# Decoder layer with pooling, dilated attention, gated mixing and feed-forward

A Trainium2 kernel in Tile, and a series of changes to it. Each change is traced through the code, then its result is given.

The kernel keeps the activations transposed in `act_t` as a high and a low F32R half, and `gemm` runs three passes over these halves into one PSUM bank. `x_sums` forms each token's mean square with matmuls against `ones`, and `rtok` and `rb_s` carry the resulting scale to the values and to the channel-wise stages. The query, key and value panels are worked through for `g` in (2, 1, 0), while generators advanced by `step` emit the pooling and attention work in between. The gates, the mixing product, the output projection and a squared-ReLU feed-forward follow over the three `CHUNKS`. Tiles rotate through single-slot tags made by `rr`, and the tracked reads and writes of each tile give the waits between engines and DMAs.

## The inputs

The reference program's inputs, by name, type and shape:

~~~text
x_prompt: float32 [1, 1024, 1024]
x_sample: float32 [8, 8, 1024]
state_pool: float32 [1, 8, 15, 512]
cache_kv1: float32 [1, 8, 128, 2, 4, 64]
cache_kv2: float32 [1, 8, 512, 2, 4, 64]
cache_kv3: float32 [1, 8, 2048, 2, 4, 64]
ln1: float32 [1, 1024]
w_in: float32 [1, 1024, 4864]
q_norm: float32 [1, 12, 64]
k_norm: float32 [1, 12, 64]
pool_lin: float32 [1, 4, 128, 128]
pool_scale: float32 [1, 512]
w_pa: float32 [1, 512, 1024]
w_pb: float32 [1, 256, 1024]
w_o: float32 [1, 1024, 1024]
ln2: float32 [1, 1024]
w_up: float32 [1, 1024, 4096]
w_down: float32 [1, 4096, 1024]
~~~

## The kernel

This version passes the check below. Parts that the changes do not touch are left out, as marked.

~~~python
from contextlib import ExitStack
import concourse.bass as bass
import concourse.tile as tile
from concourse import mybir
from concourse._compat import with_exitstack
F32 = mybir.dt.float32
F32R = mybir.dt.float32r
AF = mybir.ActivationFunctionType
ALU = mybir.AluOpType
AX = mybir.AxisListType
PSUM = bass.MemoryType.PSUM
DRAM = bass.MemoryType.DRAM
P = 128
D = 1024
SEQ = 1024
NB, NT = 8, 8
TOK = SEQ + NB * NT
KD = D // P
CH = 384
CHUNKS = ((0, 384), (384, 384), (768, 320))
EPS = 1e-6
NEG = -1.0e30
WIN = (128, 512, 2048)
DIL = (1, 4, 16)
HD = 64
KPC = 4
LOWP = -1500
@with_exitstack
def decoder_step(ctx, tc, i, o):
# ... lines 30 to 33 left out
    def pool(name, bufs=1, **kw):
        return ctx.enter_context(tc.tile_pool(name=name, bufs=bufs, **kw))
    turn = {}
    def rr(p, shape, dt, name, tag, bufs):
        n = turn[p, tag] = turn.get((p, tag), -1) + 1
        return p.tile(shape, dt, name=name, tag=f"{tag}.{n % bufs}", bufs=1)
    cp = pool("const")
    cst = cp.tile([P, i["consts"].shape[1]], F32, name="cst")
    cols = cp.tile([P, i["cols"].shape[1]], F32, name="cols")
    off = [0]
    def take(n):
        r = cst[:, off[0]:off[0] + n]
        off[0] += n
        return r
    ident, m1, m3, halves, hmask, icnt, ms0, ms1, hsel, bsel = (take(n) for n in (128, 256, 128, 64, 1, 15, 136, 136, 4, 4))
    ln1, ln2, pscale, wqc = cols[:, 0:8], cols[:, 8:16], cols[:, 16:20], cols[:, 20:26]
    ones = cp.tile([P, P], F32, name="ones")
    mhalf = cp.tile([P, 8], F32, name="mhalf")
    wqs = cp.tile([P, 6], F32, name="wqs")
    xms = cp.tile([P, 9], F32, name="xms")
    rtok = cp.tile([P, 9], F32, name="rtok")
    xeps = cp.tile([P, 9], F32, name="xeps")
    v_.memset(ones, 1.0)
    v_.memset(mhalf, -0.5)
    act_t = [cp.tile([P, KD, TOK], F32R, name=f"act{hl}") for hl in range(2)]
    act = [[t[:, k, :] for k in range(KD)] for t in act_t]
    wp = pool("w")
    throttle = []
    def split(dst_hi, dst_lo, src):
        ins = s_.activation(dst_hi, src, AF.Copy)
        v_.tensor_tensor(dst_lo, src, dst_hi.bitcast(F32), op=ALU.subtract)
        return ins
    def panel(src, name, between=None):
        n = src.shape[1]
        wt = rr(wp, [P, 2, 2048], F32R, name=f"w_{name}", tag="w", bufs=3)
        for a in range(0, n, 512):
            raw = rr(wp, [P, 512], F32, name=f"raw_{name}_{a}", tag="raw", bufs=4)
            dma(raw, src[:, a:a + 512])
            if between is not None:
                between(a // 512)
            ins = split(wt[:, 0, a:a + 512], wt[:, 1, a:a + 512], raw)
        throttle.append(ins)
        return wt
    def by_k(wt, kb=KD):
        return wt.rearrange("p s (k n) -> p s k n", k=kb)
    PASSES = ((0, 0), (0, 1), (1, 0))
    def gemm(out, n_k, lhs, rhs, half=None):
        for p, (a, b) in enumerate(PASSES):
            for k in range(n_k):
                t_.matmul(out, lhs(a, k), rhs(b, k),
                          start=(p == 0 and k == 0), stop=(p == 2 and k == n_k - 1))
                if half is not None and p == 1 and k == n_k // 2 - 1:
                    half()
    dp = pool("dram", space=DRAM)
    qkv_d = [None] + [[dp.tile([512, 768], F32, name=f"qkv_d{g}_{h}") for h in range(2)] for g in (1, 2)]
    o_d = [None, [dp.tile([512, 264], F32, name=f"o_d1_{h}") for h in range(2)], dp.tile([SEQ, 264], F32, name="o_d2")]
    amix_d = [dp.tile([P, 4, 2, CH], F32, name=f"amix_d{c}") for c in range(3)]
    attn_d = [dp.tile([P, 2, 2, CH], F32, name=f"attn_d{c}") for c in range(3)]
    mix_d = [[dp.tile([P, 2, 6 - 4 * j, CH], F32, name=f"mix_d{c}_{j}") for j in range(2)] for c in range(3)]
    rb_d = dp.tile([P, TOK], F32, name="rb_d")
    new_d = [dp.tile([NT, NB, 768], F32, name=f"new_d{g}") for g in range(3)]
    so_d = [dp.tile([NT, NB, 4, 66], F32, name=f"so_d{g}") for g in range(2)]
    acc_p = pool("acc", space=PSUM)
    BANK = {"q": 0, "k": 1, "v": 2}
    spare = [0]
    def bank(kind, name):
        return acc_p.tile([P, 512], F32, name=name, tag=f"acc.{BANK[kind]}", bufs=1)
    def short(name):
        spare[0] = (spare[0] + 1) % 5
        if spare[0] == 4:
            return acc_p.tile([P, 512], F32, name=name, tag="acc.3", bufs=1)
        return ps.tile([P, 512], F32, name=name, tag=f"t.{spare[0]}", bufs=1)
    def short4(name):
        return short(name).rearrange("p (a b) -> p a b", a=4)
    def acc_tile(name, tag="acc", bufs=4):
        return rr(acc_p, [P, 512], F32, name, tag, bufs)
    def bcast(r, n, pool_sb, pool_ps, tag):
        dg = pool_sb.tile([P, 3, P], F32, name=f"dg_{tag}", tag="dg")
        for b in range(3):
            m = min(P, n - b * P)
            v_.tensor_scalar(dg[:m, b, :m], ident[:m, :m], r[:m, b:b + 1], None, op0=ALU.mult)
        rb = pool_ps.tile([P, CH], F32, name=f"rb_{tag}", tag="rb")
        for b in range(3):
            m = min(P, n - b * P)
            t_.matmul(rb[:, b * P:b * P + m], ones[:m], dg[:m, b, :m], start=True, stop=True)
        return rb
    dma(cols, i["cols"])
# ... lines 121 to 123 left out
    sp1 = psm.enter_context(tc.tile_pool(name="smp1", bufs=1, side="right", reuse_waits="tile"))
    xp = pa.enter_context(tc.tile_pool(name="pooling", bufs=1, side="right", reuse_waits="tile"))
    xq = px.enter_context(tc.tile_pool(name="xp", bufs=1, reuse_waits="tile"))
    ps = px.enter_context(tc.tile_pool(name="ps_a", bufs=1, space=PSUM))
    rb_s = xp.tile([P, TOK], F32, name="rb_s")
    xs = {}
    def load_x(c, j):
        c0, n = CHUNKS[c]
        x = rr(xq, [P, 2, CH], F32, name=f"xs{c}_{j}", tag="xs", bufs=8)
        dma(x[:, :, :n], i["xT"][:, 2 * j:2 * j + 2, c0:c0 + n])
        for k in range(2):
            xs[c, 2 * j + k] = x[:, k, :n]
    def split_x(c, k):
        c0, n = CHUNKS[c]
        hi, lo = (act[s][k][:, c0:c0 + n] for s in range(2))
        s_.activation(hi, xs[c, k], AF.Copy, scale=ln1[:, k:k + 1])
        v_.scalar_tensor_tensor(lo, xs[c, k], ln1[:, k:k + 1], hi.bitcast(F32), op0=ALU.mult, op1=ALU.subtract)
    def first(j):
        load_x(0, j)
        split_x(0, 2 * j)
        split_x(0, 2 * j + 1)
    L = 15 + SEQ
    LS = L + NB * 23
    exts = {}
    def pool_input(ja, wt, c, hooks=(None, None)):
        c0, n = CHUNKS[c]
        pts = []
        for m in range(2):
            pt = acc_tile(f"a{2 * ja + m}_{c}")
            gemm(pt[:, :n], KD, lambda s, k: wt[:, s, k, m * P:(m + 1) * P], lambda s, k: act[s][k][:, c0:c0 + n])
            pts.append(pt)
        return pts
    def pool_evac(ja, c, pts):
        c0, n = CHUNKS[c]
        for m in range(2):
            ext = exts[2 * ja + m]
            npr = min(n, SEQ - c0)
            s_.copy(ext[:, 15 + c0:15 + c0 + npr], pts[m][:, :npr])
            if npr < n:
                s_.copy(ext[:, L:].rearrange("p (b t) -> p b t", b=NB)[:, :, 15:],
                        pts[m][:, npr:n].rearrange("p (t b) -> p b t", b=NB))
    def open_ext(g):
        exts[g] = rr(xp, [P, LS], F32, name=f"ext{g}", tag="ext", bufs=4)
        v_.memset(exts[g][:, :15], 0.0)
        dma(exts[g][:, L:].rearrange("p (b t) -> p b t", b=NB)[:, :, :15], i["stateT"][g])
    wt = by_k(panel(i["w_in"][0], "a0", first))
    dma(cst, i["consts"])
    lin = xp.tile([P, 4, P], F32, name="lin")
    dma(lin, i["lin"])
    v_.tensor_scalar(wqs, wqc, HD ** -0.5, None, op0=ALU.mult)
    open_ext(0)
    open_ext(1)
    def x_sums(c):
        n = CHUNKS[c][1]
        rt = [rr(ps, [P, 1], F32, name=f"rt{c}_{b}", tag="rt", bufs=3) for b in range(3)]
        for k in range(KD):
            for b in range(3):
                w = min(P, n - b * P)
                t_.matmul(rt[b][:w], xs[c, k][:, b * P:b * P + w], ones[:, :1], start=(k == 0), stop=(k == KD - 1))
        for b in range(3):
            w = min(P, n - b * P)
            col = slice(3 * c + b, 3 * c + b + 1)
            v_.tensor_scalar(xms[:w, col], rt[b][:w], 1.0 / D, EPS, op0=ALU.mult, op1=ALU.add)
            g_.tensor_tensor(rtok[:w, col], xms[:w, col], mhalf[:w, :1], op=ALU.pow)
            v_.tensor_scalar(xeps[:w, col], xms[:w, col], EPS, None, op0=ALU.mult)
    def x_scale(c):
        c0, n = CHUNKS[c]
        rb = bcast(rtok[:, 3 * c:3 * c + 3], n, xq, ps, f"x{c}")
        s_.copy(rb_s[:, c0:c0 + n], rb[:, :n])
    for c, (c0, n) in enumerate(CHUNKS):
        if c < 2:
            for j in range(4):
                load_x(c + 1, j)
        pool_evac(0, c, pool_input(0, wt, c))
        for k in range(KD):
            s_.activation(xs[c, k], xs[c, k], AF.Square)
        if c < 2:
            for k in range(KD):
                split_x(c + 1, k)
        if c:
            x_sums(c - 1)
    w1 = by_k(panel(i["w_in"][1], "a1"))
# ... lines 206 to 217 left out
    def pooling(g):
# ... lines 219 to 231 left out
        fx = xp.tile([P, 15], F32, name=f"fx{g}", tag="fx")
# ... lines 233 to 238 left out
    def pool_branch():
        for g in range(4):
            dp_, ds_ = pooling(g)
            yield
            for c, (c0, n) in enumerate(CHUNKS):
                yield
                pl = short(f"pl{g}_{c}")
                npr = min(n, SEQ - c0)
                t_.matmul(pl[:, :npr], lin[:, g, :], dp_[:, c0:c0 + npr], start=True, stop=True)
                if npr < n:
                    t_.matmul(pl[:, npr:n].rearrange("p (t b) -> p t b", b=NB), lin[:, g, :], ds_, start=True, stop=True)
                st = rr(amp, [P, 2, CH], F32R, name=f"am{g}_{c}", tag="am", bufs=2)
                s_.activation(st[:, 0, :n], pl[:, :n], AF.Copy, scale=pscale[:, g:g + 1])
                v_.scalar_tensor_tensor(st[:, 1, :n], pl[:, :n], pscale[:, g:g + 1], st[:, 0, :n].bitcast(F32),
                                        op0=ALU.mult, op1=ALU.subtract)
                dma_st(amix_d[c][:, g, :, :n], st[:, :, :n].bitcast(F32))
    ap1 = pb.enter_context(tc.tile_pool(name="att1", bufs=1, reuse_waits="tile"))
    ps = pb.enter_context(tc.tile_pool(name="ps_b", bufs=1, space=PSUM, reuse_waits="tile"))
    amp = pam.enter_context(tc.tile_pool(name="amix", bufs=1, reuse_waits="tile"))
    osm = sp1.tile([P, 3, 4, 66], F32, name="osm")
    active, waiting, cool = [], [], [0]
    done, primed = set(), set()
    def start(gen, tag, now=False, first=False):
        def run():
            yield from gen
            done.add(tag)
        if now:
            r = run()
            next(r)
            active.append(r)
        else:
            waiting.insert(0 if first else len(waiting), run())
    def step():
        for r in list(active):
            if next(r, True):
                active.remove(r)
        cool[0] -= 1
        for r in waiting[:2]:
            if r not in primed:
                primed.add(r)
                next(r)
        if waiting and cool[0] <= 0:
            r = waiting.pop(0)
            if not next(r, True):
                active.append(r)
            cool[0] = 2
    def qkv_block(g, wts, blk, name, sample):
        n = NB * NT if sample else P
        cols_ = slice(blk * P, blk * P + n)
        qkv = rr(ap1, [P, 768], F32, name=f"qkv{name}", tag="qkv", bufs=2)
        vt = qkv[:n, 512:]
        if g == 0 and not sample:
            vt = rr(ap, [P, 256], F32, name=f"v{name}", tag="v0", bufs=3)
        for j in range(3):
            pt = bank("qkv"[j], f"p{'qkv'[j]}{name}")
            wt = by_k(wts[j])
            gemm(pt[:n, :256], KD, lambda s, k: act[s][k][:, cols_], lambda s, k: wt[:, s, k, :])
            if j < 2:
                ms = rr(ap1, [P, 4], F32, name=f"ms{name}_{j}", tag="ms", bufs=4)
                r = rr(ap1, [P, 4], F32, name=f"mr{name}_{j}", tag="mr", bufs=4)
                for h in range(4):
                    s_.activation(qkv[:n, j * 256 + h * HD:j * 256 + (h + 1) * HD], pt[:n, h * HD:(h + 1) * HD], AF.Square,
                                  accum_out=ms[:n, h:h + 1])
                v_.tensor_scalar(ms[:n], ms[:n], 1.0 / HD, xeps[:n, blk:blk + 1], op0=ALU.mult, op1=ALU.add)
                g_.tensor_tensor(r[:n], ms[:n], mhalf[:n, :4], op=ALU.pow)
                for h in range(4):
                    hs = slice(h * HD, (h + 1) * HD)
                    if j == 0:
                        s_.activation(qkv[:n, hs], pt[:n, hs], AF.Copy, scale=r[:n, h:h + 1])
                    else:
                        v_.scalar_tensor_tensor(qkv[:n, 256 + h * HD:256 + (h + 1) * HD], pt[:n, hs], r[:n, h:h + 1],
                                                wrow[:n, hs], op0=ALU.mult, op1=ALU.mult)
            else:
                s_.activation(vt, pt[:n, :256], AF.Copy, scale=rtok[:n, blk:blk + 1])
            step()
        return qkv, vt
    def transposed(g, src, name, k_only=False, n=P, tag="qkT"):
        tp = short4(f"tq{name}")
        for j in range(2 if k_only else 0, 4):
            t_.transpose(tp[:, j, :n], src[:n, j * P:(j + 1) * P], ident[:n, :n])
        qkT = rr(ap, [P, 4, P], F32, name=f"qkT{name}", tag=tag, bufs=2)
        for j in range(0 if k_only else 2):
            s_.activation(qkT[:, j, :n], tp[:, j, :n], AF.Copy, scale=wqs[:, 2 * g + j:2 * g + j + 1])
        v_.tensor_copy(qkT[:, 2:, :n], tp[:, 2:, :n])
        return qkT
    def attention(g, keys, qT, name, local):
        st = rr(ap, [P, 8], F32, name=f"st{name}", tag="st", bufs=6)
        nk = len(keys)
        mask = m3 if g == 2 else (m1 if nk == 2 else m1[:, P:])
        W = nk * P
        sc = [short(f"s{name}_{e}").rearrange("p (a b) -> p a b", a=2) for e in range(2)]
        for hp in range(2):
            for j, (kT, _) in enumerate(keys):
                for e in range(2):
                    rows = slice(e * HD, (e + 1) * HD)
                    t_.matmul(sc[e][:, hp, j * P:(j + 1) * P], qT[rows, hp, :], kT[rows, 2 + hp, :], start=True, stop=True)
        done.add(name)
        sms = []
        for e in range(2):
            sm = rr(ap, [P, 2, 256], F32, name=f"sm{name}_{e}", tag="sm", bufs=3)
            sms.append(sm)
            v_.tensor_tensor(sm[:, :, :W], sc[e][:, :, :W], mask.unsqueeze(1).to_broadcast([P, 2, W]), op=ALU.add)
            v_.tensor_reduce(st[:, e:4:2], sm[:, :, :W], axis=AX.X, op=ALU.max, negate=True)
            for hp in range(2):
                h = 2 * hp + e
                s_.activation(sm[:, hp, :W], sm[:, hp, :W], AF.Exp, bias=st[:, h:h + 1],
                              accum_out=st[:, 4 + h:5 + h])
        yield
        yield
        pTs = []
        for e in range(2):
            tp = short4(f"tp{name}_{e}")
            for hp in range(2):
                for j in range(nk):
                    t_.transpose(tp[:, hp * nk + j, :], sms[e][:, hp, j * P:(j + 1) * P], ident)
            pT = rr(ap, [P, 4, P], F32, name=f"pT{name}_{e}", tag="pT", bufs=3)
            pTs.append(pT)
            s_.copy(pT[:, :2 * nk, :], tp[:, :2 * nk, :])
            yield
        po = short(f"po{name}")[:, :256]
        for e in range(2):
            for hp in range(2):
                h = 2 * hp + e
                for j, (_, vr) in enumerate(keys):
                    t_.matmul(po[:, h * HD:(h + 1) * HD], pTs[e][:, hp * nk + j, :], vr[:, h * HD:(h + 1) * HD],
                              start=(j == 0), stop=(j == nk - 1))
        if local:
            out = rr(ap, [P, 264], F32, name=f"oc{name}", tag="oc0", bufs=2)
        else:
            out = rr(ap, [P, 264], F32, name=f"oc{name}", tag="oc", bufs=1)
        s_.copy(out[:, :256], po)
        v_.tensor_copy(out[:, 256:], st)
        return out
    def weights(nm, den, name):
        mm = rr(ap, [P, 4], F32, name=f"cm{name}", tag="cm", bufs=2)
        e = rr(ap, [P, 3, 4], F32, name=f"ce{name}", tag="ce", bufs=2)
        w = rr(ap, [P, 3, 4], F32, name=f"cw{name}", tag="cw", bufs=2)
        v_.tensor_reduce(mm, nm.rearrange("p g h -> p h g"), axis=AX.X, op=ALU.min)
        v_.tensor_tensor(e, mm.unsqueeze(1).to_broadcast([P, 3, 4]), nm, op=ALU.subtract)
        s_.activation(e, e, AF.Exp)
        v_.tensor_tensor(w, e, den, op=ALU.mult)
        v_.tensor_reduce(mm, w.rearrange("p g h -> p h g"), axis=AX.X, op=ALU.add)
        v_.reciprocal(mm, mm)
        v_.tensor_tensor(e, e, mm.unsqueeze(1).to_broadcast([P, 3, 4]), op=ALU.mult)
        return e
    def weigh(oc, e):
        for g in range(3):
            v_.tensor_tensor(oc[g], oc[g], e[:, g, :].unsqueeze(2).to_broadcast([P, 4, HD]), op=ALU.mult)
        v_.tensor_tensor(oc[0], oc[0], oc[1], op=ALU.add)
        v_.tensor_tensor(oc[0], oc[0], oc[2], op=ALU.add)
    def store_attn(tp, n, t0, name):
        st = ap.tile([P, 2, 2, P], F32R, name=f"at{name}", tag="at")
        split_ps(st[:, :, 0, :n], st[:, :, 1, :n], tp)
        c = t0 // CH
        dma_st(attn_d[c][:, :, :, t0 - c * CH:t0 - c * CH + n], st[:, :, :, :n].bitcast(F32))
    def split_ps(hi, lo, src):
        s_.activation(hi, src, AF.Copy)
        v_.tensor_tensor(lo, src, hi.bitcast(F32), op=ALU.subtract)
    def load_block(g, r, h, name):
        ld = rr(ap, [P, 512], F32, name=f"ld{name}", tag="ld", bufs=2)
        lv = rr(ap, [P, 256], F32, name=f"lv{name}", tag="ldv", bufs=4)
        if g == 1:
            src = qkv_d[1][h].rearrange("(l r) c -> r l c", r=4)[r]
            dma(ld, src[:, :512])
            dma(lv, src[:, 512:])
        else:
            for q in range(2):
                src = qkv_d[2][q].rearrange("(n r) c -> r n c", r=8)[r]
                dma(ld[64 * q:64 * q + 64], src[:, :512])
                dma(lv[64 * q:64 * q + 64], src[:, 512:])
        return ld, lv
    def strided_attention(g, r, h=0):
        name = f"g{g}r{r}h{h}"
        blocks = ([load_block(g, r, 0, name + "p")] if h else []) + [load_block(g, r, h, name)]
        yield
        keys = []
        for j, (ld, lv) in enumerate(blocks):
            own = j == len(blocks) - 1
            qkT = transposed(g, ld, name if own else name + "p", not own)
            keys.append((qkT, lv))
        yield
        oc = yield from attention(g, keys, qkT, name, False)
        if g == 1:
            dst = o_d[1][h].rearrange("(l r) c -> r l c", r=4)[r]
        else:
            dst = o_d[2].rearrange("(n r) c -> r n c", r=8)[r]
        dma_st(dst, oc)
    prev0 = {}
    def local_attention(b, qkv, vt):
        name = f"g0b{b}"
        yield
        yield
        while b > 1 and f"g0b{b - 1}" not in done:
            yield
        qkT = transposed(0, qkv, name, tag="qkT0")
        prev0[b] = (qkT, vt)
        start(local_rest(b), (0, b), first=True)
    def local_rest(b):
        name = f"g0b{b}"
        t0 = b * P
        qkT = prev0[b][0]
        yield
        yield
        oc = yield from attention(0, ([prev0[b - 1]] if b else []) + [prev0[b]], qkT, name, True)
        while not {(2, r, 0) for r in range(8)} | {(1, r, b // 4) for r in range(4)} <= done:
            yield
        ol = ap.tile([P, 2, 264], F32, name=f"ol{name}", tag="ol")
        dma(ol[:, 0, :], o_d[1][b // 4][t0 % 512:t0 % 512 + P])
        dma(ol[:, 1, :], o_d[2][t0:t0 + P])
        md = rr(ap, [P, 3, 8], F32, name=f"md{name}", tag="md", bufs=2)
        v_.tensor_copy(md[:, 0, :], oc[:, 256:])
        v_.tensor_copy(md[:, 1:, :], ol[:, :, 256:])
        e = weights(md[:, :, :4], md[:, :, 4:], name)
        o3 = [x[:, :256].rearrange("p (h d) -> p h d", h=4) for x in (oc, ol[:, 0, :], ol[:, 1, :])]
        weigh(o3, e)
        yield
        yield
        tp = short4(f"tc{name}")
        for j in range(2):
            t_.transpose(tp[:, j, :], oc[:, j * P:(j + 1) * P], ident)
        store_attn(tp[:, :2, :], P, t0, name)
    def piece(kv, j, name):
        t = rr(sp1, [P, KPC, 256], F32, name=f"pc{name}", tag="pc", bufs=2)
        src = i["cache_kv3"]
        for hf in range(2):
            a = bass.AP(tensor=src.tensor, offset=src.offset + (64 * hf + j) * DIL[2] * NB * 512 + kv * 256,
                        ap=[[512, NT * NB], [DIL[2] * NB * 512, KPC], [1, 256]])
            dma(t[64 * hf:64 * hf + 64], a)
        return t
    def sample_own_keys(qs):
        g = 2
        sc = sp1.tile([P, 65, 4], F32, name="sc", tag="sc")
# ... lines 471 to 476 left out
        st = sp1.tile([P, 256], F32, name="ss", tag="ss")
# ... lines 478 to 497 left out
    def sample_shared_keys(g, qkv):
        R = DIL[g]
        U = NT // R
# ... lines 501 to 504 left out
        qkn = sp.tile([P, 4, 64], F32, name=f"qkn{g}", tag=f"qkn{g}")
# ... lines 506 to 508 left out
        for bg in range(2):
            name = f"s{g}{bg}"
            bs = slice(4 * bg, 4 * bg + 4)
            p = sp.tile([P, 136], F32, name=f"p{name}", tag="sp")
            ob = rr(sp, [P, 66], F32, name=f"ob{name}", tag="ob", bufs=2)
            for r in range(R):
# ... lines 515 to 519 left out
                qS = sp.tile([P, 4, 2, 32], F32, name=f"qS{name}_{r}", tag="qS")
# ... lines 521 to 536 left out
            vn = sp.tile([32, 256], F32, name=f"vn{name}", tag="vn")
            for t in range(NT):
                dma(vn[4 * t:4 * t + 4], new_d[g][t, bs, 512:])
            px = sp.tile([P, NT, 4], F32, name=f"px{name}", tag="px")
# ... lines 541 to 547 left out
            pn = sp.tile([32, P], F32, name=f"pn{name}", tag="pn")
            v_.tensor_copy(pn, tp[:32, 1, :])
            pT = sp.tile([P, 4, R, 32], F32, name=f"pT{name}", tag="spT")
# ... lines 551 to 557 left out
            od = sp.tile([P, 4, HD], F32, name=f"od{name}", tag="od")
# ... lines 559 to 577 left out
    def sample_finish():
# ... lines 579 to 584 left out
        res = sp.tile([P, 256], F32, name="sres", tag="od")
# ... lines 586 to 613 left out
    def own_step(every):
        count[0] += 1
        if count[0] % every == 0:
            with tc.high_priority(offset=LOWP):
                if next(own_keys, True) is not None and (2, "own") not in done:
                    done.add((2, "own"))
    ap = sp = None
    start(pool_branch(), "p", now=True)
    for g in (2, 1, 0):
        if g == 1:
# ... lines 624 to 626 left out
            ap = pb2.enter_context(tc.tile_pool(name="att2", bufs=1, reuse_waits="tile"))
            sp = psm2.enter_context(tc.tile_pool(name="smp2", bufs=1, side="right", reuse_waits="tile"))
        wrow = ap1.tile([P, 256], F32, name=f"wrow{g}", tag="wrow")
# ... lines 630 to 633 left out
        W = WIN[g]
        dma_st(o[f"kv{g + 1}_sample"][W - NT:].rearrange("t b c -> (t b) c"), qkv[:64, 256:])
        dma_st(new_d[g].rearrange("t b c -> (t b) c"), qkv[:64])
        if g == 2:
            qs = sp1.tile([P, 768], F32, name="qs")
            for hf in range(2):
                dma(qs[64 * hf:64 * hf + 64], new_d[g].rearrange("t b c -> (t b) c"))
            wq = sp1.tile([P, 256], F32, name="wq", tag="ss")
# ... lines 642 to 652 left out
        for b in range(8):
# ... lines 654 to 656 left out
            if SEQ - t0 <= WIN[g]:
                row = t0 - (SEQ - min(WIN[g], SEQ))
                dst = o[f"kv{g + 1}_prompt"][row:row + P]
                if g:
                    dma_st(dst, qkv[:, 256:])
                else:
                    dma_st(dst[:, :256], qkv[:, 256:512])
                    dma_st(dst[:, 256:], vt)
            if g > 0:
                dma_st(qkv_d[g][b // 4][t0 % 512:t0 % 512 + P], qkv)
            else:
                start(local_attention(b, qkv, vt), (0, "in", b), now=True)
            if g == 1 and b == 3:
                for r in range(4):
                    start(strided_attention(1, r, 0), (1, r, 0))
            for _ in range(3 if g == 2 else 1):
                own_step(1)
            if g == 0 and b == 4:
                while (2, "own") not in done:
                    own_step(1)
                start(sample_finish(), "s", now=True)
    while "s" not in done:
        step()
    psm2.close()
    psm.close()
    pc = ExitStack()
    gp = pc.enter_context(tc.tile_pool(name="gates", bufs=1, side="right", reuse_waits="tile"))
    rb_g = gp.tile([P, TOK], F32, name="rb_g")
    dma(rb_g, rb_d)
    units = [(c, m) for c in range(3) for m in range(2)]
    def gate(x, d, c, m, wt, bufs):
        c0, n = CHUNKS[c]
        pg = acc_tile(f"pg{x}{d}_{c}_{m}")
        gemm(pg[:, :n], KD, lambda s, k: wt[:, s, k, m * P:(m + 1) * P], lambda s, k: act[s][k][:, c0:c0 + n], step)
        t = rr(gp, [P, CH], F32, name=f"sg{x}{d}_{c}_{m}", tag=f"sg{x}", bufs=bufs)
        v_.tensor_tensor(t[:, :n], pg[:, :n], rb_g[:, c0:c0 + n], op=ALU.mult)
        s_.activation(t[:, :n], t[:, :n], AF.Sigmoid)
        step()
        return t
    for d in range(4):
        wga = by_k(panel(i["w_in"][11 + d], f"ga{d}"))
        sga = [gate("a", d, c, m, wga, 6) for c, m in units]
        if d == 0:
            while active or waiting:
                step()
            pb2.close()
            pb.close()
            abp = pc.enter_context(tc.tile_pool(name="ab", bufs=1, reuse_waits="tile"))
            psc = pc.enter_context(tc.tile_pool(name="ps_c", bufs=1, space=PSUM, reuse_waits="tile"))
            ab = [abp.tile([P, 6, 2, n], F32R, name=f"ab{c}") for c, (c0, n) in enumerate(CHUNKS)]
            for c, (c0, n) in enumerate(CHUNKS):
                g_.dma_start(ab[c][:, :4], amix_d[c][:, :, :, :n])
                g_.dma_start(ab[c][:, 4:], attn_d[c][:, :, :, :n])
        wgb = by_k(panel(i["w_in"][15 + d], f"gb{d}"))
        wab = by_k(panel(i["w_ab"][d], f"ab{d}"))
        for u, (c, m) in enumerate(units):
            n = CHUNKS[c][1]
            ms = slice(m * P, (m + 1) * P)
            name = f"{d}_{c}_{m}"
            ga, gb = sga[u], gate("b", d, c, m, wgb, 2)
            pa_ = rr(psc, [P, CH], F32, name=f"pa{name}", tag="pa", bufs=2)
            gemm(pa_[:, :n], 4, lambda s, k: wab[:, s, k, ms], lambda s, k: ab[c][:, k, s, :n])
            pb_ = rr(psc, [P, CH], F32, name=f"pb{name}", tag="pb", bufs=2)
            gemm(pb_[:, :n], 2, lambda s, k: wab[:, s, 4 + k, ms], lambda s, k: ab[c][:, 4 + k, s, :n])
            v_.tensor_tensor(ga[:, :n], pa_[:, :n], ga[:, :n], op=ALU.mult)
            v_.tensor_tensor(gb[:, :n], pb_[:, :n], gb[:, :n], op=ALU.mult)
            v_.tensor_tensor(ga[:, :n], ga[:, :n], gb[:, :n], op=ALU.add)
            st = rr(gp, [P, 2, CH], F32R, name=f"mx{name}", tag="mx", bufs=2)
            split(st[:, 0, :n], st[:, 1, :n], ga[:, :n])
            dma_st(mix_d[c][d // 3][:, :, 2 * (d % 3) + m, :n], st[:, :, :n].bitcast(F32))
    pc.close()
    yp = pool("y", reuse_waits="tile")
    y = [yp.tile([P, TOK], F32, name=f"y{k}") for k in range(KD)]
    rbh = yp.tile([P, TOK], F32, name="rbh")
    pd = ExitStack()
    hp = pd.enter_context(tc.tile_pool(name="h", bufs=1, side="right", reuse_waits="tile"))
    ps = pd.enter_context(tc.tile_pool(name="ps_d", bufs=1, space=PSUM, reuse_waits="tile"))
    for c, (c0, n) in enumerate(CHUNKS):
        for j, ks in enumerate((slice(0, 6), slice(6, 8))):
            for s in range(2):
                g_.dma_start(act_t[s][:, ks, c0:c0 + n], mix_d[c][j][:, s, :, :n])
    sqa = [hp.tile([P, n], F32, name=f"sqa{c}") for c, (c0, n) in enumerate(CHUNKS)]
    hms = hp.tile([P, 9], F32, name="hms")
    hr = hp.tile([P, 9], F32, name="hr")
    def norm_sums(c):
        n = CHUNKS[c][1]
        rt = ps.tile([P, 3], F32, name=f"rth{c}", tag="rt")
        for b in range(3):
            w = min(P, n - b * P)
            t_.matmul(rt[:w, b:b + 1], sqa[c][:, b * P:b * P + w], ones[:, :1], start=True, stop=True)
        for b, w in ((slice(0, n // P), P), (slice(n // P, 3), n % P)):
            if w and b.stop > b.start:
                col = slice(3 * c + b.start, 3 * c + b.stop)
                v_.tensor_scalar(hms[:w, col], rt[:w, b], 1.0 / D, EPS, op0=ALU.mult, op1=ALU.add)
                g_.tensor_tensor(hr[:w, col], hms[:w, col], mhalf[:w, b], op=ALU.pow)
    def norm_scale(c):
        c0, n = CHUNKS[c]
        rb = bcast(hr[:, 3 * c:3 * c + 3], n, hp, ps, f"h{c}")
        s_.copy(rbh[:, c0:c0 + n], rb[:, :n])
    todo = []
    for d in range(4):
        wt = by_k(panel(i["w_o"][d], f"o{d}"))
        for c, (c0, n) in enumerate(CHUNKS):
            xr = rr(hp, [P, 2, CH], F32, name=f"xr{d}_{c}", tag="xr", bufs=2)
            dma(xr[:, :, :n], i["xT"][:, 2 * d:2 * d + 2, c0:c0 + n])
            for m in range(2):
                kk = 2 * d + m
                po = acc_tile(f"ph{kk}_{c}")
                gemm(po[:, :n], KD, lambda s, k: wt[:, s, k, m * P:(m + 1) * P], lambda s, k: act[s][k][:, c0:c0 + n])
                v_.tensor_tensor(y[kk][:, c0:c0 + n], po[:, :n], xr[:, m, :n], op=ALU.add)
                if kk == 0:
                    s_.activation(sqa[c], y[kk][:, c0:c0 + n], AF.Square)
                else:
                    sq = rr(hp, [P, CH], F32, name=f"hq{kk}_{c}", tag="hq", bufs=2)
                    s_.activation(sq[:, :n], y[kk][:, c0:c0 + n], AF.Square)
                    v_.tensor_tensor(sqa[c], sqa[c], sq[:, :n], op=ALU.add)
                if todo:
                    todo.pop(0)()
            if d == 3:
                for k in range(KD):
                    hi, lo = (act[s][k][:, c0:c0 + n] for s in range(2))
                    s_.activation(hi, y[k][:, c0:c0 + n], AF.Copy, scale=ln2[:, k:k + 1])
                    v_.scalar_tensor_tensor(lo, y[k][:, c0:c0 + n], ln2[:, k:k + 1], hi.bitcast(F32),
                                            op0=ALU.mult, op1=ALU.subtract)
                todo += [lambda c=c: norm_sums(c), lambda c=c: norm_scale(c)]
    NG = 16
    fp = None
    for f in range(NG):
        wt = by_k(panel(i["w_up"][f], f"u{f}"))
        zz = []
        for c, (c0, n) in enumerate(CHUNKS):
            pzs = []
            for m in range(2):
                pz = acc_tile(f"pz{f}_{c}_{m}")
                gemm(pz[:, :n], KD, lambda s, k: wt[:, s, k, m * P:(m + 1) * P], lambda s, k: act[s][k][:, c0:c0 + n])
                pzs.append(pz)
                if todo:
                    todo.pop(0)()
            if fp is None:
                pd.close()
                fp = ctx.enter_context(tc.tile_pool(name="ffn", bufs=1, side="right", reuse_waits="tile"))
                ps = ctx.enter_context(tc.tile_pool(name="ps_e", bufs=1, space=PSUM, reuse_waits="tile"))
            z = rr(fp, [P, 2, 2, CH], F32R, name=f"z{f}_{c}", tag="z", bufs=4)
            zz.append(z)
            for m in range(2):
                r = rr(fp, [P, CH], F32, name=f"r{f}_{c}_{m}", tag="r", bufs=2)
                q = rr(fp, [P, CH], F32, name=f"q{f}_{c}_{m}", tag="q", bufs=2)
                v_.scalar_tensor_tensor(r[:, :n], pzs[m][:, :n], 0.0, rbh[:, c0:c0 + n], op0=ALU.max, op1=ALU.mult)
                s_.activation(z[:, m, 0, :n], r[:, :n], AF.Square)
                v_.tensor_tensor(q[:, :n], r[:, :n], r[:, :n], op=ALU.mult)
                v_.tensor_tensor(z[:, m, 1, :n], q[:, :n], z[:, m, 0, :n].bitcast(F32), op=ALU.subtract)
        wt = by_k(panel(i["w_down"][f], f"d{f}"), 2)
        for c, (c0, n) in enumerate(CHUNKS):
            for k in range(KD):
                py = rr(ps, [P, CH], F32, name=f"py{f}_{c}_{k}", tag="py", bufs=4)
                gemm(py[:, :n], 2, lambda s, m: wt[:, s, m, k * P:(k + 1) * P], lambda s, m: zz[c][:, m, s, :n])
                yc = y[k][:, c0:c0 + n]
                v_.tensor_tensor(yc, yc, py[:, :n], op=ALU.add)
                if f == NG - 1:
                    dma_st(o["yT"][k * P:(k + 1) * P, c0:c0 + n], yc)
    shifts = []
    for g, rows in ((2, 60), (1, 63), (0, 60)):
        src, dst = i[f"cache_kv{g + 1}"], o[f"kv{g + 1}_sample"]
        for w in range(0, WIN[g] - NT, rows):
            cut = lambda t, a: t[a:a + rows].rearrange("w b c -> w (b c)").rearrange("w (x c) -> (w x) c", x=2)
            shifts.append((cut(dst, w), cut(src, w + NT)))
    late = throttle[13:]
    for n, (d, a) in enumerate(shifts):
        ins = g_.dma_start(d, a)
        tc.add_manual_dep(ins.ins, late[n].ins.name,
# ... lines 827 to 848 left out
_OUTS = {
# ... lines 850 to 856 left out
    def panels(w, kb, n):
        return c(w.reshape(kb, 128, -1, n).transpose(2, 1, 0, 3).reshape(-1, 128, kb * n))
# ... lines 859 to 893 left out
def kernel(**inputs):
# ... lines 895 to 902 left out
    for name, a in data.items():
        arrays[f"in_{name}_dram"] = a
        ins[name] = nc.dram_tensor(f"in_{name}_dram", a.shape, _mybir.dt.from_np(a.dtype), kind="ExternalInput").ap()
    for name, shape in _OUTS.items():
        outs[name] = nc.dram_tensor(f"out_{name}_dram", shape, F32, kind="ExternalOutput").ap()
# ... lines 908 to 912 left out
~~~

## The check

Each version is built for the chip and then run in the instruction-level simulator with its race detector on. The run must end, and the outputs must be finite and agree with the reference within bounds. A version can fail by a data race (a PSUM bank conflict among them), a semaphore race, a deadlock, NaN or inf, wrong values, a read of memory that it has not written, or a refusal by the build. The simulator fills memory that was never written with NaN and refuses most reads of bytes that still belong to an earlier tile. Tile gives a tile its slot at its first write; tiles of one tag take their slots in the order in which the code first writes them, while other ready work may be reordered; a deadlock over slots is found when the kernel is built.

## Change 1, to the kernel above

~~~diff
--- before.py
+++ after.py
@@ -89,7 +89,7 @@
     o_d = [None, [dp.tile([512, 264], F32, name=f"o_d1_{h}") for h in range(2)], dp.tile([SEQ, 264], F32, name="o_d2")]
     amix_d = [dp.tile([P, 4, 2, CH], F32, name=f"amix_d{c}") for c in range(3)]
     attn_d = [dp.tile([P, 2, 2, CH], F32, name=f"attn_d{c}") for c in range(3)]
-    mix_d = [[dp.tile([P, 2, 6 - 4 * j, CH], F32, name=f"mix_d{c}_{j}") for j in range(2)] for c in range(3)]
+    mix_d = [dp.tile([P, 2, 6, CH], F32, name=f"mix_d{c}") for c in range(3)]
     rb_d = dp.tile([P, TOK], F32, name="rb_d")
     new_d = [dp.tile([NT, NB, 768], F32, name=f"new_d{g}") for g in range(3)]
     so_d = [dp.tile([NT, NB, 4, 66], F32, name=f"so_d{g}") for g in range(2)]
@@ -131,8 +131,16 @@
         c0, n = CHUNKS[c]
         x = rr(xq, [P, 2, CH], F32, name=f"xs{c}_{j}", tag="xs", bufs=8)
         dma(x[:, :, :n], i["xT"][:, 2 * j:2 * j + 2, c0:c0 + n])
+        xs[c, "t", j] = x[:, :, :n]
         for k in range(2):
             xs[c, 2 * j + k] = x[:, k, :n]
+    def square_x(c):
+        t = [xs[c, "t", j] for j in range(4)]
+        for j in range(4):
+            s_.activation(t[j], t[j], AF.Square)
+        g_.tensor_tensor(t[0], t[0], t[1], op=ALU.add)
+        g_.tensor_tensor(t[2], t[2], t[3], op=ALU.add)
+        g_.tensor_tensor(t[0], t[0], t[2], op=ALU.add)
     def split_x(c, k):
         c0, n = CHUNKS[c]
         hi, lo = (act[s][k][:, c0:c0 + n] for s in range(2))
@@ -147,11 +155,13 @@
     exts = {}
     def pool_input(ja, wt, c, hooks=(None, None)):
         c0, n = CHUNKS[c]
-        pts = []
-        for m in range(2):
-            pt = acc_tile(f"a{2 * ja + m}_{c}")
-            gemm(pt[:, :n], KD, lambda s, k: wt[:, s, k, m * P:(m + 1) * P], lambda s, k: act[s][k][:, c0:c0 + n])
-            pts.append(pt)
+        pts = [acc_tile(f"a{2 * ja + m}_{c}") for m in range(2)]
+        for k in range(0, KD, 2):
+            for p, (a, b) in enumerate(PASSES):
+                for m in range(2):
+                    for kk in (k, k + 1):
+                        t_.matmul(pts[m][:, :n], wt[:, a, kk, m * P:(m + 1) * P], act[b][kk][:, c0:c0 + n],
+                                  start=(p == 0 and kk == 0), stop=(p == 2 and kk == KD - 1))
         return pts
     def pool_evac(ja, c, pts):
         c0, n = CHUNKS[c]
@@ -195,8 +205,7 @@
             for j in range(4):
                 load_x(c + 1, j)
         pool_evac(0, c, pool_input(0, wt, c))
-        for k in range(KD):
-            s_.activation(xs[c, k], xs[c, k], AF.Square)
+        square_x(c)
         if c < 2:
             for k in range(KD):
                 split_x(c + 1, k)
@@ -669,7 +678,7 @@
             if g == 1 and b == 3:
                 for r in range(4):
                     start(strided_attention(1, r, 0), (1, r, 0))
-            for _ in range(3 if g == 2 else 1):
+            for _ in range(2 if g else 1):
                 own_step(1)
             if g == 0 and b == 4:
                 while (2, "own") not in done:
@@ -683,6 +692,7 @@
     gp = pc.enter_context(tc.tile_pool(name="gates", bufs=1, side="right", reuse_waits="tile"))
     rb_g = gp.tile([P, TOK], F32, name="rb_g")
     dma(rb_g, rb_d)
+    last = []
     units = [(c, m) for c in range(3) for m in range(2)]
     def gate(x, d, c, m, wt, bufs):
         c0, n = CHUNKS[c]
@@ -721,9 +731,19 @@
             v_.tensor_tensor(ga[:, :n], pa_[:, :n], ga[:, :n], op=ALU.mult)
             v_.tensor_tensor(gb[:, :n], pb_[:, :n], gb[:, :n], op=ALU.mult)
             v_.tensor_tensor(ga[:, :n], ga[:, :n], gb[:, :n], op=ALU.add)
-            st = rr(gp, [P, 2, CH], F32R, name=f"mx{name}", tag="mx", bufs=2)
-            split(st[:, 0, :n], st[:, 1, :n], ga[:, :n])
-            dma_st(mix_d[c][d // 3][:, :, 2 * (d % 3) + m, :n], st[:, :, :n].bitcast(F32))
+            if d < 3:
+                st = rr(gp, [P, 2, CH], F32R, name=f"mx{name}", tag="mx", bufs=2)
+                split(st[:, 0, :n], st[:, 1, :n], ga[:, :n])
+                dma_st(mix_d[c][:, :, 2 * d + m, :n], st[:, :, :n].bitcast(F32))
+            else:
+                last.append((c, m, ga))
+                if m == 1:
+                    c0 = CHUNKS[c][0]
+                    for _, j, t in last:
+                        split(*(act[s][6 + j][:, c0:c0 + n] for s in range(2)), t[:, :n])
+                    last.clear()
+                    for s in range(2):
+                        g_.dma_start(act_t[s][:, :6, c0:c0 + n], mix_d[c][:, s, :, :n])
     pc.close()
     yp = pool("y", reuse_waits="tile")
     y = [yp.tile([P, TOK], F32, name=f"y{k}") for k in range(KD)]
@@ -731,10 +751,6 @@
     pd = ExitStack()
     hp = pd.enter_context(tc.tile_pool(name="h", bufs=1, side="right", reuse_waits="tile"))
     ps = pd.enter_context(tc.tile_pool(name="ps_d", bufs=1, space=PSUM, reuse_waits="tile"))
-    for c, (c0, n) in enumerate(CHUNKS):
-        for j, ks in enumerate((slice(0, 6), slice(6, 8))):
-            for s in range(2):
-                g_.dma_start(act_t[s][:, ks, c0:c0 + n], mix_d[c][j][:, s, :, :n])
     sqa = [hp.tile([P, n], F32, name=f"sqa{c}") for c, (c0, n) in enumerate(CHUNKS)]
     hms = hp.tile([P, 9], F32, name="hms")
     hr = hp.tile([P, 9], F32, name="hr")
@@ -778,7 +794,7 @@
                     s_.activation(hi, y[k][:, c0:c0 + n], AF.Copy, scale=ln2[:, k:k + 1])
                     v_.scalar_tensor_tensor(lo, y[k][:, c0:c0 + n], ln2[:, k:k + 1], hi.bitcast(F32),
                                             op0=ALU.mult, op1=ALU.subtract)
-                todo += [lambda c=c: norm_sums(c), lambda c=c: norm_scale(c)]
+                todo += [lambda: None, lambda c=c: norm_sums(c), lambda c=c: norm_scale(c)]
     NG = 16
     fp = None
     for f in range(NG):
@@ -793,6 +809,8 @@
                 if todo:
                     todo.pop(0)()
             if fp is None:
+                while todo:
+                    todo.pop(0)()
                 pd.close()
                 fp = ctx.enter_context(tc.tile_pool(name="ffn", bufs=1, side="right", reuse_waits="tile"))
                 ps = ctx.enter_context(tc.tile_pool(name="ps_e", bufs=1, space=PSUM, reuse_waits="tile"))
~~~

The change adds squared `xs` tiles together in `square_x`, reorders `pool_input`, alters `own_step` pacing, writes the last mix panel straight into `act`, and adjusts `todo`. Two things are to be checked: whether `x_sums` counts each squared row exactly once after the in-place adds, and whether each chunk of `act_t` is overwritten only after the last `gate` matmul that reads it.

`square_x(c)` squares four `[P, 2, n]` tiles, two rows each, and then adds in place: `t[0]` takes `t[1]`, `t[2]` takes `t[3]`, and `t[0]` takes the new `t[2]`. With S0 to S3 for the tiles' squares, memory then holds S0+S1+S2+S3, S1, S2+S3 and S3. `x_sums` still runs `for k in range(KD)` over all eight rows, up to `stop=(k == KD - 1)`. `rt[b]` therefore receives S0+2·S1+2·S2+3·S3, which is sixteen row sums where eight belong.

`xms` multiplies this by `1.0 / D`. For rows of equal size the mean square doubles, and `rtok`, its power -0.5, falls to about 0.707 of its value. `vt` is scaled by `rtok`, so the value halves of the stored cache rows are too small, and `x_scale` spreads the same error over `rb_s`.

At `d == 3` the writes into `act` stand under `if m == 1:`, behind both `gate("b", ...)` calls of chunk c and all six `sga` gates. No later gate reads that chunk, so this place holds. The miscounted squares alone make the outputs wrong.

Verdict: it gives wrong values.

Result: the version gave wrong values.

~~~text
output 0 (1, 1024, 1024): relative error 1.143e-01 (under 2e-2 is asked for); farthest at (0, 0, 936): -202.9884033203125 for -120.9723892211914
output 1 (8, 8, 1024): relative error 1.220e-01 (under 2e-2 is asked for); farthest at (5, 0, 892): -25.272926330566406 for 49.641517639160156
output 2 (1, 1, 15, 512): relative error 2.945e-01 (under 2e-2 is asked for); farthest at (0, 0, 14, 348): -7.245240211486816 for -10.39500904083252
output 3 (1, 1, 128, 2, 4, 64): relative error 1.696e-01 (under 2e-2 is asked for); farthest at (0, 0, 22, 1, 2, 23): 8.46583080291748 for 12.156965255737305
output 4 (1, 1, 512, 2, 4, 64): relative error 1.691e-01 (under 2e-2 is asked for); farthest at (0, 0, 208, 1, 1, 45): 9.216468811035156 for 13.025068283081055
[cut]
~~~

## Change 2, to the kernel above

~~~diff
--- before.py
+++ after.py
@@ -89,7 +89,7 @@
     o_d = [None, [dp.tile([512, 264], F32, name=f"o_d1_{h}") for h in range(2)], dp.tile([SEQ, 264], F32, name="o_d2")]
     amix_d = [dp.tile([P, 4, 2, CH], F32, name=f"amix_d{c}") for c in range(3)]
     attn_d = [dp.tile([P, 2, 2, CH], F32, name=f"attn_d{c}") for c in range(3)]
-    mix_d = [[dp.tile([P, 2, 6 - 4 * j, CH], F32, name=f"mix_d{c}_{j}") for j in range(2)] for c in range(3)]
+    mix_d = [dp.tile([P, 2, 6, CH], F32, name=f"mix_d{c}") for c in range(3)]
     rb_d = dp.tile([P, TOK], F32, name="rb_d")
     new_d = [dp.tile([NT, NB, 768], F32, name=f"new_d{g}") for g in range(3)]
     so_d = [dp.tile([NT, NB, 4, 66], F32, name=f"so_d{g}") for g in range(2)]
@@ -131,8 +131,16 @@
         c0, n = CHUNKS[c]
         x = rr(xq, [P, 2, CH], F32, name=f"xs{c}_{j}", tag="xs", bufs=8)
         dma(x[:, :, :n], i["xT"][:, 2 * j:2 * j + 2, c0:c0 + n])
+        xs[c, "t", j] = x[:, :, :n]
         for k in range(2):
             xs[c, 2 * j + k] = x[:, k, :n]
+    def square_x(c):
+        t = [xs[c, "t", j] for j in range(4)]
+        for j in range(4):
+            s_.activation(t[j], t[j], AF.Square)
+        g_.tensor_tensor(t[0], t[0], t[1], op=ALU.add)
+        g_.tensor_tensor(t[2], t[2], t[3], op=ALU.add)
+        g_.tensor_tensor(t[0], t[0], t[2], op=ALU.add)
     def split_x(c, k):
         c0, n = CHUNKS[c]
         hi, lo = (act[s][k][:, c0:c0 + n] for s in range(2))
@@ -147,11 +155,13 @@
     exts = {}
     def pool_input(ja, wt, c, hooks=(None, None)):
         c0, n = CHUNKS[c]
-        pts = []
-        for m in range(2):
-            pt = acc_tile(f"a{2 * ja + m}_{c}")
-            gemm(pt[:, :n], KD, lambda s, k: wt[:, s, k, m * P:(m + 1) * P], lambda s, k: act[s][k][:, c0:c0 + n])
-            pts.append(pt)
+        pts = [acc_tile(f"a{2 * ja + m}_{c}") for m in range(2)]
+        for k in range(0, KD, 2):
+            for p, (a, b) in enumerate(PASSES):
+                for m in range(2):
+                    for kk in (k, k + 1):
+                        t_.matmul(pts[m][:, :n], wt[:, a, kk, m * P:(m + 1) * P], act[b][kk][:, c0:c0 + n],
+                                  start=(p == 0 and kk == 0), stop=(p == 2 and kk == KD - 1))
         return pts
     def pool_evac(ja, c, pts):
         c0, n = CHUNKS[c]
@@ -176,10 +186,10 @@
     def x_sums(c):
         n = CHUNKS[c][1]
         rt = [rr(ps, [P, 1], F32, name=f"rt{c}_{b}", tag="rt", bufs=3) for b in range(3)]
-        for k in range(KD):
-            for b in range(3):
-                w = min(P, n - b * P)
-                t_.matmul(rt[b][:w], xs[c, k][:, b * P:b * P + w], ones[:, :1], start=(k == 0), stop=(k == KD - 1))
+        for b in range(3):
+            w = min(P, n - b * P)
+            for k in range(2):
+                t_.matmul(rt[b][:w], xs[c, k][:, b * P:b * P + w], ones[:, :1], start=(k == 0), stop=(k == 1))
         for b in range(3):
             w = min(P, n - b * P)
             col = slice(3 * c + b, 3 * c + b + 1)
@@ -683,6 +693,7 @@
     gp = pc.enter_context(tc.tile_pool(name="gates", bufs=1, side="right", reuse_waits="tile"))
     rb_g = gp.tile([P, TOK], F32, name="rb_g")
     dma(rb_g, rb_d)
+    last = []
     units = [(c, m) for c in range(3) for m in range(2)]
     def gate(x, d, c, m, wt, bufs):
         c0, n = CHUNKS[c]
@@ -721,9 +732,19 @@
             v_.tensor_tensor(ga[:, :n], pa_[:, :n], ga[:, :n], op=ALU.mult)
             v_.tensor_tensor(gb[:, :n], pb_[:, :n], gb[:, :n], op=ALU.mult)
             v_.tensor_tensor(ga[:, :n], ga[:, :n], gb[:, :n], op=ALU.add)
-            st = rr(gp, [P, 2, CH], F32R, name=f"mx{name}", tag="mx", bufs=2)
-            split(st[:, 0, :n], st[:, 1, :n], ga[:, :n])
-            dma_st(mix_d[c][d // 3][:, :, 2 * (d % 3) + m, :n], st[:, :, :n].bitcast(F32))
+            if d < 3:
+                st = rr(gp, [P, 2, CH], F32R, name=f"mx{name}", tag="mx", bufs=2)
+                split(st[:, 0, :n], st[:, 1, :n], ga[:, :n])
+                dma_st(mix_d[c][:, :, 2 * d + m, :n], st[:, :, :n].bitcast(F32))
+            else:
+                last.append((c, m, ga))
+                if m == 1:
+                    c0 = CHUNKS[c][0]
+                    for _, j, t in last:
+                        split(*(act[s][6 + j][:, c0:c0 + n] for s in range(2)), t[:, :n])
+                    last.clear()
+                    for s in range(2):
+                        g_.dma_start(act_t[s][:, :6, c0:c0 + n], mix_d[c][:, s, :, :n])
     pc.close()
     yp = pool("y", reuse_waits="tile")
     y = [yp.tile([P, TOK], F32, name=f"y{k}") for k in range(KD)]
@@ -731,10 +752,6 @@
     pd = ExitStack()
     hp = pd.enter_context(tc.tile_pool(name="h", bufs=1, side="right", reuse_waits="tile"))
     ps = pd.enter_context(tc.tile_pool(name="ps_d", bufs=1, space=PSUM, reuse_waits="tile"))
-    for c, (c0, n) in enumerate(CHUNKS):
-        for j, ks in enumerate((slice(0, 6), slice(6, 8))):
-            for s in range(2):
-                g_.dma_start(act_t[s][:, ks, c0:c0 + n], mix_d[c][j][:, s, :, :n])
     sqa = [hp.tile([P, n], F32, name=f"sqa{c}") for c, (c0, n) in enumerate(CHUNKS)]
     hms = hp.tile([P, 9], F32, name="hms")
     hr = hp.tile([P, 9], F32, name="hr")
@@ -778,7 +795,7 @@
                     s_.activation(hi, y[k][:, c0:c0 + n], AF.Copy, scale=ln2[:, k:k + 1])
                     v_.scalar_tensor_tensor(lo, y[k][:, c0:c0 + n], ln2[:, k:k + 1], hi.bitcast(F32),
                                             op0=ALU.mult, op1=ALU.subtract)
-                todo += [lambda c=c: norm_sums(c), lambda c=c: norm_scale(c)]
+                todo += [lambda: None, lambda c=c: norm_sums(c), lambda c=c: norm_scale(c)]
     NG = 16
     fp = None
     for f in range(NG):
@@ -793,6 +810,8 @@
                 if todo:
                     todo.pop(0)()
             if fp is None:
+                while todo:
+                    todo.pop(0)()
                 pd.close()
                 fp = ctx.enter_context(tc.tile_pool(name="ffn", bufs=1, side="right", reuse_waits="tile"))
                 ps = ctx.enter_context(tc.tile_pool(name="ps_e", bufs=1, space=PSUM, reuse_waits="tile"))
~~~

The change defines `square_x`, reduces `x_sums` to two rows, reorders `pool_input`, writes the last mix panel straight into `act`, and drains `todo` before `pd.close()`. Two things are to be checked: whether each chunk of `act_t` is overwritten only after its last `gate` matmul, and whether `xs[c, 0]` and `xs[c, 1]` together hold the squares of all eight rows when `x_sums` reads them.

At `d == 3` the six `gate("a", ...)` calls in `sga` come before the unit loop, and `gate("b", ...)` for (c, 0) and (c, 1) comes before the `if m == 1:` block. That block splits two `ga` tiles into rows 6 and 7 of `act` and loads rows 0 to 5 from `mix_d[c]`, stored earlier at index `2 * d + m`. Gates of later units read other columns. Each chunk is overwritten only after its last gate matmul.

`square_x` holds the adds that would gather the rows, but the chunk loop does not call it. The loop keeps `s_.activation(xs[c, k], xs[c, k], AF.Square)` for each k, so `xs[c, 0]` and `xs[c, 1]` hold their own squares and nothing of rows 2 to 7. `x_sums` now stops at `k == 1`: 256 of 1024 features enter `rt[b]`.

The factor is still `1.0 / D`. For rows of equal size the mean square is a quarter of the true one and `rtok` about twice too large. `vt` and `rb_s` carry that factor into the cached values and the channel-wise stages.

Verdict: it gives wrong values.

Result: the version gave wrong values.

~~~text
output 0 (1, 1024, 1024): relative error 1.904e-01 (under 2e-2 is asked for); farthest at (0, 0, 517): 66.59242248535156 for -64.34635925292969
output 1 (8, 8, 1024): relative error 1.950e-01 (under 2e-2 is asked for); farthest at (0, 7, 1022): -290.24798583984375 for -168.83641052246094
output 2 (1, 1, 15, 512): relative error 1.061e+00 (under 2e-2 is asked for); farthest at (0, 0, 14, 348): -23.433767318725586 for -10.39500904083252
output 3 (1, 1, 128, 2, 4, 64): relative error 5.876e-01 (under 2e-2 is asked for); farthest at (0, 0, 22, 1, 2, 23): 27.043773651123047 for 12.156965255737305
output 4 (1, 1, 512, 2, 4, 64): relative error 5.843e-01 (under 2e-2 is asked for); farthest at (0, 0, 126, 1, 1, 35): 25.523815155029297 for 11.912263870239258
[cut]
~~~

## Change 3, to the kernel above

~~~diff
--- before.py
+++ after.py
@@ -89,7 +89,7 @@
     o_d = [None, [dp.tile([512, 264], F32, name=f"o_d1_{h}") for h in range(2)], dp.tile([SEQ, 264], F32, name="o_d2")]
     amix_d = [dp.tile([P, 4, 2, CH], F32, name=f"amix_d{c}") for c in range(3)]
     attn_d = [dp.tile([P, 2, 2, CH], F32, name=f"attn_d{c}") for c in range(3)]
-    mix_d = [[dp.tile([P, 2, 6 - 4 * j, CH], F32, name=f"mix_d{c}_{j}") for j in range(2)] for c in range(3)]
+    mix_d = [dp.tile([P, 2, 6, CH], F32, name=f"mix_d{c}") for c in range(3)]
     rb_d = dp.tile([P, TOK], F32, name="rb_d")
     new_d = [dp.tile([NT, NB, 768], F32, name=f"new_d{g}") for g in range(3)]
     so_d = [dp.tile([NT, NB, 4, 66], F32, name=f"so_d{g}") for g in range(2)]
@@ -131,8 +131,16 @@
         c0, n = CHUNKS[c]
         x = rr(xq, [P, 2, CH], F32, name=f"xs{c}_{j}", tag="xs", bufs=8)
         dma(x[:, :, :n], i["xT"][:, 2 * j:2 * j + 2, c0:c0 + n])
+        xs[c, "t", j] = x[:, :, :n]
         for k in range(2):
             xs[c, 2 * j + k] = x[:, k, :n]
+    def square_x(c):
+        t = [xs[c, "t", j] for j in range(4)]
+        for j in range(4):
+            s_.activation(t[j], t[j], AF.Square)
+        g_.tensor_tensor(t[0], t[0], t[1], op=ALU.add)
+        g_.tensor_tensor(t[2], t[2], t[3], op=ALU.add)
+        g_.tensor_tensor(t[0], t[0], t[2], op=ALU.add)
     def split_x(c, k):
         c0, n = CHUNKS[c]
         hi, lo = (act[s][k][:, c0:c0 + n] for s in range(2))
@@ -147,11 +155,13 @@
     exts = {}
     def pool_input(ja, wt, c, hooks=(None, None)):
         c0, n = CHUNKS[c]
-        pts = []
-        for m in range(2):
-            pt = acc_tile(f"a{2 * ja + m}_{c}")
-            gemm(pt[:, :n], KD, lambda s, k: wt[:, s, k, m * P:(m + 1) * P], lambda s, k: act[s][k][:, c0:c0 + n])
-            pts.append(pt)
+        pts = [acc_tile(f"a{2 * ja + m}_{c}") for m in range(2)]
+        for k in range(0, KD, 2):
+            for p, (a, b) in enumerate(PASSES):
+                for m in range(2):
+                    for kk in (k, k + 1):
+                        t_.matmul(pts[m][:, :n], wt[:, a, kk, m * P:(m + 1) * P], act[b][kk][:, c0:c0 + n],
+                                  start=(p == 0 and kk == 0), stop=(p == 2 and kk == KD - 1))
         return pts
     def pool_evac(ja, c, pts):
         c0, n = CHUNKS[c]
@@ -176,10 +186,10 @@
     def x_sums(c):
         n = CHUNKS[c][1]
         rt = [rr(ps, [P, 1], F32, name=f"rt{c}_{b}", tag="rt", bufs=3) for b in range(3)]
-        for k in range(KD):
-            for b in range(3):
-                w = min(P, n - b * P)
-                t_.matmul(rt[b][:w], xs[c, k][:, b * P:b * P + w], ones[:, :1], start=(k == 0), stop=(k == KD - 1))
+        for b in range(3):
+            w = min(P, n - b * P)
+            for k in range(2):
+                t_.matmul(rt[b][:w], xs[c, k][:, b * P:b * P + w], ones[:, :1], start=(k == 0), stop=(k == 1))
         for b in range(3):
             w = min(P, n - b * P)
             col = slice(3 * c + b, 3 * c + b + 1)
@@ -195,8 +205,7 @@
             for j in range(4):
                 load_x(c + 1, j)
         pool_evac(0, c, pool_input(0, wt, c))
-        for k in range(KD):
-            s_.activation(xs[c, k], xs[c, k], AF.Square)
+        square_x(c)
         if c < 2:
             for k in range(KD):
                 split_x(c + 1, k)
@@ -669,7 +678,7 @@
             if g == 1 and b == 3:
                 for r in range(4):
                     start(strided_attention(1, r, 0), (1, r, 0))
-            for _ in range(3 if g == 2 else 1):
+            for _ in range(2 if g else 1):
                 own_step(1)
             if g == 0 and b == 4:
                 while (2, "own") not in done:
@@ -683,6 +692,7 @@
     gp = pc.enter_context(tc.tile_pool(name="gates", bufs=1, side="right", reuse_waits="tile"))
     rb_g = gp.tile([P, TOK], F32, name="rb_g")
     dma(rb_g, rb_d)
+    last = []
     units = [(c, m) for c in range(3) for m in range(2)]
     def gate(x, d, c, m, wt, bufs):
         c0, n = CHUNKS[c]
@@ -721,9 +731,19 @@
             v_.tensor_tensor(ga[:, :n], pa_[:, :n], ga[:, :n], op=ALU.mult)
             v_.tensor_tensor(gb[:, :n], pb_[:, :n], gb[:, :n], op=ALU.mult)
             v_.tensor_tensor(ga[:, :n], ga[:, :n], gb[:, :n], op=ALU.add)
-            st = rr(gp, [P, 2, CH], F32R, name=f"mx{name}", tag="mx", bufs=2)
-            split(st[:, 0, :n], st[:, 1, :n], ga[:, :n])
-            dma_st(mix_d[c][d // 3][:, :, 2 * (d % 3) + m, :n], st[:, :, :n].bitcast(F32))
+            if d < 3:
+                st = rr(gp, [P, 2, CH], F32R, name=f"mx{name}", tag="mx", bufs=2)
+                split(st[:, 0, :n], st[:, 1, :n], ga[:, :n])
+                dma_st(mix_d[c][:, :, 2 * d + m, :n], st[:, :, :n].bitcast(F32))
+            else:
+                last.append((c, m, ga))
+                if m == 1:
+                    c0 = CHUNKS[c][0]
+                    for _, j, t in last:
+                        split(*(act[s][6 + j][:, c0:c0 + n] for s in range(2)), t[:, :n])
+                    last.clear()
+                    for s in range(2):
+                        g_.dma_start(act_t[s][:, :6, c0:c0 + n], mix_d[c][:, s, :, :n])
     pc.close()
     yp = pool("y", reuse_waits="tile")
     y = [yp.tile([P, TOK], F32, name=f"y{k}") for k in range(KD)]
@@ -731,10 +751,6 @@
     pd = ExitStack()
     hp = pd.enter_context(tc.tile_pool(name="h", bufs=1, side="right", reuse_waits="tile"))
     ps = pd.enter_context(tc.tile_pool(name="ps_d", bufs=1, space=PSUM, reuse_waits="tile"))
-    for c, (c0, n) in enumerate(CHUNKS):
-        for j, ks in enumerate((slice(0, 6), slice(6, 8))):
-            for s in range(2):
-                g_.dma_start(act_t[s][:, ks, c0:c0 + n], mix_d[c][j][:, s, :, :n])
     sqa = [hp.tile([P, n], F32, name=f"sqa{c}") for c, (c0, n) in enumerate(CHUNKS)]
     hms = hp.tile([P, 9], F32, name="hms")
     hr = hp.tile([P, 9], F32, name="hr")
@@ -778,7 +794,7 @@
                     s_.activation(hi, y[k][:, c0:c0 + n], AF.Copy, scale=ln2[:, k:k + 1])
                     v_.scalar_tensor_tensor(lo, y[k][:, c0:c0 + n], ln2[:, k:k + 1], hi.bitcast(F32),
                                             op0=ALU.mult, op1=ALU.subtract)
-                todo += [lambda c=c: norm_sums(c), lambda c=c: norm_scale(c)]
+                todo += [lambda: None, lambda c=c: norm_sums(c), lambda c=c: norm_scale(c)]
     NG = 16
     fp = None
     for f in range(NG):
@@ -793,6 +809,8 @@
                 if todo:
                     todo.pop(0)()
             if fp is None:
+                while todo:
+                    todo.pop(0)()
                 pd.close()
                 fp = ctx.enter_context(tc.tile_pool(name="ffn", bufs=1, side="right", reuse_waits="tile"))
                 ps = ctx.enter_context(tc.tile_pool(name="ps_e", bufs=1, space=PSUM, reuse_waits="tile"))
~~~

The change adds squared `xs` tiles in `square_x`, sums two rows in `x_sums`, reorders `pool_input`, alters `own_step` pacing, writes the last mix panel straight into `act`, and adjusts `todo`. Two things are to be checked: whether `xs[c, 0]` and `xs[c, 1]` hold all eight rows' squares when `x_sums` reads them, and whether each chunk of `act_t` is overwritten only after its last `gate` matmul.

`square_x(c)` stands after `pool_input(0, wt, c)`, and so after `split_x(c, k)` has been given the unsquared rows. Its adds leave S0+S1+S2+S3, the squares of all four tiles, in `t[0]`, whose two rows are `xs[c, 0]` and `xs[c, 1]`. `x_sums` reads just these two, so every square counts once. `load_x(2, j)` takes a slot of chunk 0 only after its last reader, the `x_sums(0)` matmuls for `j` 0 and the adds of `square_x(0)` for the others, and none of these needs anything from chunk 2.

At `d == 3` the block under `if m == 1:` follows both `gate("b", ...)` calls of chunk c and all of `sga`. It fills rows 6 and 7 by `split` and rows 0 to 5 from `mix_d[c]`; later gates read other columns.

`pool_input` keeps two groups open, each with one `start` and its own 2 KiB tile. The Trainium skill's page "PSUM — Partial Sum Buffer" confines a start's clearing to its bank, so neither partial sum is lost. `while todo:` issues the remaining sums and scales before `pd.close()`, while `ps` is still `ps_d`. The `own_step` calls still drain `own_keys` before `b == 4`.

Verdict: it passes the check.

Result: the version passed the check.
